# A change to a kernel

A Trainium2 kernel in Tile. Each change is traced through the code before it is run; then its result is given, and at the end why.

## The inputs

From the reference program:

~~~python
D_MODEL = 1024
BATCH = 1
SEQ = 1024
DEPTH = 2
N_A = max(1, DEPTH // 2)
N_B = DEPTH - N_A
D_CONV = D_MODEL
CONV_K = 3
N_HEADS = 16
HEAD_DIM = D_MODEL // N_HEADS
D_ATTN = N_HEADS * HEAD_DIM
Q_BLOCK = 128
EPS = 1e-6
kernel_name = "yoco_shortconv_stickbreaking_adaln"
_drawn_inputs = setup_inputs
def setup_inputs(seed: int = 0) -> dict:
    key = jax.random.key(seed)
    ks = jax.random.split(key, 20)
    D = D_MODEL
    nrm = lambda k, shape, s: jax.random.normal(k, shape, jnp.float32) * s
    return {
        "x": nrm(ks[0], (BATCH, SEQ, D), 1.0),
        "c": nrm(ks[1], (BATCH, D), 1.0),
        "a_mod_w": nrm(ks[2], (N_A, D, 3 * D), 0.02),
        "a_mod_b": nrm(ks[3], (N_A, 3 * D), 0.01),
        "a_norm_g": 1.0 + nrm(ks[4], (N_A, D), 0.02),
        "a_w_in": nrm(ks[5], (N_A, D, 4 * D_CONV), D ** -0.5),
        "a_conv_w": nrm(ks[6], (N_A, CONV_K, D_CONV), CONV_K ** -0.5),
        "a_w_out": nrm(ks[7], (N_A, D_CONV, D), D_CONV ** -0.5),
        "kv_mod_w": nrm(ks[8], (D, 2 * D), 0.02),
        "kv_mod_b": nrm(ks[9], (2 * D,), 0.01),
        "kv_norm_g": 1.0 + nrm(ks[10], (D,), 0.02),
        "w_kv": nrm(ks[11], (D, 2 * D_ATTN), D ** -0.5),
        "b_mod_w": nrm(ks[12], (N_B, D, 3 * D), 0.02),
        "b_mod_b": nrm(ks[13], (N_B, 3 * D), 0.01),
        "b_norm_g": 1.0 + nrm(ks[14], (N_B, D), 0.02),
        "b_w_qz": nrm(ks[15], (N_B, D, 2 * D_ATTN), D ** -0.5),
        "b_w_out": nrm(ks[16], (N_B, D_ATTN, D), D_ATTN ** -0.5),
        "final_norm_g": 1.0 + nrm(ks[17], (D,), 0.02),
    }
def setup_inputs(seed=0):
    import zlib
    import numpy as np
    out = dict(_drawn_inputs(seed))
    spreads = {}
    factors = {'a_mod_b': 3.91,
     'a_norm_g': 3.72,
     'kv_mod_b': 8.0,
     'kv_norm_g': 8.0,
     'b_mod_b': 8.0,
     'b_norm_g': 8.0,
     'final_norm_g': 2.885}
    for name, (base, spread) in spreads.items():
        noise = np.random.default_rng([zlib.crc32(name.encode()), seed]).standard_normal(out[name].shape)
        drawn = base * np.exp(spread * noise) if base else spread * noise
        out[name] = __import__('jax').numpy.asarray(drawn.astype(out[name].dtype))
    for name, factor in factors.items():
        out[name] = (out[name] * factor).astype(out[name].dtype)
    return out
~~~

## The kernel

This version passes the check below.

~~~python
import math
from contextlib import ExitStack
import concourse.bass as bass
import concourse.tile as tile
from concourse import mybir
from concourse._compat import with_exitstack
from concourse.masks import make_identity
F32 = mybir.dt.float32
F32R = mybir.dt.float32r
AF = mybir.ActivationFunctionType
ALU = mybir.AluOpType
AX = mybir.AxisListType.X
P = 128
D = 1024
T = 1024
KT = D // P
HALF = 512
NH = T // HALF
DH = 64
NPAIR = 8
EPS = 1e-6
LATE = 7
EARLY = 4
CHUNKS = ((0, 512), (512, 768), (768, 1024))
C_C, C_AB, C_KVB, C_BB, C_AG, C_KVG, C_BG, C_FG, C_CW = 0, 8, 32, 48, 72, 80, 88, 96, 104
@with_exitstack
def decoder_kernel(ctx, tc, vecs, xT, a_mod, kv_mod, b_mod, w_in, w_out_a, w_kv, w_qz, w_out_b, outT):
    nc = tc.nc
    PSUM = bass.MemoryType.PSUM
    const = ctx.enter_context(tc.tile_pool(name="const", bufs=1))
    wpool = ctx.enter_context(tc.tile_pool(name="wpool", bufs=1))
    xk = ctx.enter_context(tc.tile_pool(name="xk", bufs=16))
    dram = ctx.enter_context(tc.tile_pool(name="dram", bufs=1, space=bass.MemoryType.DRAM))
    psum = ctx.enter_context(tc.tile_pool(name="psum", bufs=1, space=PSUM))
    PS_BUFS = {"mm": 3, "z": 2, "tr": 2, "o": 1}
    seq = [0]
    def ps_tile(tag):
        return psum.tile([P, HALF], F32, name=f"ps_{tag}", tag=tag, bufs=PS_BUFS[tag])
    def ps_any():
        tags = ("mm", "z", "tr", "mm", "z", "tr", "mm")
        seq[0] += 1
        return ps_tile(tags[seq[0] % len(tags)])
    vec = const.tile([P, 128], F32, name="vec")
    nc.sync.dma_start(vec, vecs)
    zid = const.tile([P, T], F32, name="zid")
    nc.gpsimd.memset(zid[:, :T - P], 0.0)
    ident = zid[:, T - P:]
    make_identity(nc, ident)
    cs = const.tile([P, 8], F32, name="cs")
    nc.scalar.activation(cs, vec[:, C_C:C_C + 8], AF.Sigmoid)
    nc.vector.tensor_mul(cs, cs, vec[:, C_C:C_C + 8])
    x1_dram = dram.tile([KT, P, T], F32, name="x1_dram")
    og_dram = dram.tile([NPAIR, P, T], F32, name="og_dram")
    def raw_tile():
        return wpool.tile([P, KT * P], F32, name="raw", tag="raw", bufs=3)
    def column_sums(out, src):
        n = src.shape[1] // P
        for c0 in range(0, n, 4):
            w = min(4, n - c0)
            ps = ps_tile("o")
            for i in range(w):
                nc.tensor.transpose(ps[:, i * P:(i + 1) * P], src[:, (c0 + i) * P:(c0 + i + 1) * P], ident)
            nc.vector.tensor_reduce(out[:, c0:c0 + w], ps[:, :w * P].rearrange("p (n k) -> p n k", k=P), AX, ALU.add)
    def gemv(w, part, stage=None):
        acc = tmp.tile([P, D], F32, name="gacc", tag="gacc", bufs=1)
        width = D if stage else HALF
        for kt in range(KT):
            for c0 in range(0, D, width):
                raw = stage() if stage else tmp.tile([P, HALF], F32, name="graw", tag="graw", bufs=2)
                nc.sync.dma_start(raw, w[kt * P:(kt + 1) * P, part * D + c0:part * D + c0 + width])
                sl = slice(c0, c0 + width)
                if kt == 0:
                    nc.vector.tensor_scalar(acc[:, sl], raw, cs[:, 0:1], None, op0=ALU.mult)
                else:
                    nc.vector.scalar_tensor_tensor(acc[:, sl], raw, cs[:, kt:kt + 1], acc[:, sl],
                                                   op0=ALU.mult, op1=ALU.add)
        s = const.tile([P, 8], F32, name="gsum", tag="gsum", bufs=2)
        column_sums(s, acc)
        return s
    def mod_vec(w, part, bias_col, name, stage=None):
        s = gemv(w, part, stage)
        v = const.tile([P, 8], F32, name=name)
        nc.vector.tensor_add(v, s, vec[:, bias_col + 8 * part:bias_col + 8 * part + 8])
        return v
    def mod_gain(w, part, bias_col, g_col, name, stage=None):
        s = gemv(w, part, stage)
        v = const.tile([P, 8], F32, name=name)
        nc.vector.tensor_add(v, s, vec[:, bias_col + 8 * part:bias_col + 8 * part + 8])
        nc.vector.scalar_tensor_tensor(v, v, 1.0, vec[:, g_col:g_col + 8], op0=ALU.add, op1=ALU.mult)
        return v
    def load_weights(src, gain=None, hi_tag="whi", lo_tag="wlo", pool=None, bufs=2, stage=None):
        raw = (stage or raw_tile)()
        nc.sync.dma_start(raw, src)
        w = raw
        if gain is not None:
            w = raw_tile()
            nc.gpsimd.tensor_tensor(
                w.rearrange("p (k n) -> p k n", k=KT), raw.rearrange("p (k n) -> p k n", k=KT),
                gain.unsqueeze(2).broadcast_to([P, KT, P]), op=ALU.mult)
        hi = (pool or wpool).tile([P, KT * P], F32R, name="whi", tag=hi_tag, bufs=bufs)
        lo = (pool or wpool).tile([P, KT * P], F32R, name="wlo", tag=lo_tag, bufs=bufs)
        nc.scalar.activation(hi, w, AF.Copy)
        nc.gpsimd.tensor_tensor(lo, w, hi.bitcast(F32), op=ALU.subtract)
        return raw, hi, lo
    def shift_terms(raw, shift):
        acc = const.tile([P, P], F32, name="bacc", tag="bacc", bufs=3)
        nc.vector.tensor_scalar(acc, raw[:, 0:P], shift[:, 0:1], None, op0=ALU.mult)
        for kt in range(1, KT):
            nc.vector.scalar_tensor_tensor(
                acc, raw[:, kt * P:(kt + 1) * P], shift[:, kt:kt + 1], acc, op0=ALU.mult, op1=ALU.add)
        return acc
    def shift_bias(acc, tag):
        bias = const.tile([P, 1], F32, name="bias", tag="bias", bufs=8)
        ps = ps_tile(tag)
        nc.tensor.transpose(ps[:, :P], acc, ident)
        nc.vector.tensor_reduce(bias, ps[:, :P], AX, ALU.add)
        return bias
    def linear(ps, w, ah, al, sl, kts=range(KT)):
        hi, lo = w
        for kt in kts:
            wh, wl = hi[:, kt * P:(kt + 1) * P], lo[:, kt * P:(kt + 1) * P]
            nc.tensor.matmul(ps, lhsT=wh, rhs=ah[kt][:, sl], start=(kt == kts[0]), stop=False)
            nc.tensor.matmul(ps, lhsT=wh, rhs=al[kt][:, sl], start=False, stop=False)
            nc.tensor.matmul(ps, lhsT=wl, rhs=ah[kt][:, sl], start=False, stop=(kt == kts[-1]))
    def rms_scale(ssq, rbc, lo_t=0, hi_t=T):
        n = (hi_t - lo_t) // P
        v = const.tile([P, 8], F32, name="rv", tag="rv", bufs=2)[:, :n]
        y = const.tile([P, 8], F32, name="ry", tag="ry", bufs=2)[:, :n]
        t = const.tile([P, 8], F32, name="rt", tag="rt", bufs=2)[:, :n]
        column_sums(v, ssq[:, lo_t:hi_t])
        nc.vector.tensor_scalar(v, v, 1.0 / D, EPS, op0=ALU.mult, op1=ALU.add)
        I32 = mybir.dt.int32
        nc.vector.tensor_scalar(t.bitcast(I32), v.bitcast(I32), 1, None, op0=ALU.arith_shift_right)
        nc.vector.tensor_scalar(y.bitcast(I32), t.bitcast(I32), -1.0, float(0x5F3759DF), op0=ALU.mult, op1=ALU.add)
        for _ in range(3):
            nc.vector.tensor_mul(t, y, y)
            nc.vector.scalar_tensor_tensor(t, t, -0.5, v, op0=ALU.mult, op1=ALU.mult)
            nc.vector.scalar_tensor_tensor(y, t, 1.5, y, op0=ALU.add, op1=ALU.mult)
        for c0 in range(0, n, 4):
            pb = ps_tile("o")
            w = min(4, n - c0)
            for i in range(c0, c0 + w):
                nc.tensor.transpose(pb[:, (i - c0) * P:(i - c0 + 1) * P], y[:, i:i + 1].broadcast_to([P, P]), ident)
            nc.vector.tensor_copy(rbc[:, lo_t + c0 * P:lo_t + (c0 + w) * P], pb[:, :w * P])
    def halves():
        return [slice(h * HALF, (h + 1) * HALF) for h in range(NH)]
    def split(hi, lo, full, lo_eng):
        nc.scalar.activation(hi, full, AF.Copy)
        lo_eng.tensor_tensor(lo, full, hi.bitcast(F32), op=ALU.subtract)
    papw = ExitStack()
    yk = papw.enter_context(tc.tile_pool(name="yk", bufs=16))
    tmp = papw.enter_context(tc.tile_pool(name="tmpa", bufs=1))
    def stile():
        return tmp.tile([P, HALF], F32, name="s", tag="s", bufs=10)
    rbc_a = const.tile([P, T], F32, name="rbc", tag="rbc", bufs=1)
    def ytile():
        return yk.tile([P, T], F32, name="stage", tag="yk")
    M_B, M_C, M_U, M_Z = 0, 1, 2, 3
    gain_a = mod_gain(a_mod, 1, C_AB, C_AG, "gain_a", ytile)
    first = {m: load_weights(w_in[m * KT], stage=ytile) for m in (M_C, M_U)}
    xh, xl = [], []
    ssq = tmp.tile([P, T], F32, name="ssq", tag="ssq", bufs=1)
    for kt in range(KT):
        xr = ytile()
        nc.sync.dma_start(xr, xT[kt * P:(kt + 1) * P, :])
        h = xk.tile([P, T], F32R, name="xh", tag="xk")
        l = xk.tile([P, T], F32R, name="xl", tag="xk")
        nc.scalar.activation(h, xr, AF.Copy, scale=gain_a[:, kt:kt + 1])
        nc.vector.scalar_tensor_tensor(l, xr, gain_a[:, kt:kt + 1], h.bitcast(F32), op0=ALU.mult, op1=ALU.subtract)
        xh.append(h)
        xl.append(l)
        if kt == 0:
            nc.scalar.activation(ssq, xr, AF.Square)
        else:
            nc.scalar.activation(xr, xr, AF.Square)
            nc.gpsimd.tensor_tensor(ssq, ssq, xr, op=ALU.add)
    def lin(w):
        out = []
        for sl in halves():
            ps = ps_any()
            linear(ps, w, xh, xl, sl)
            out.append(ps)
        return out
    first = {m: (w[0], lin(w[1:])) for m, w in first.items()}
    rms_scale(ssq, rbc_a)
    shift_a = mod_vec(a_mod, 0, C_AB, "shift_a", ytile)
    PARTS = [("gate_a", a_mod, 2, C_AB, None), ("shift_kv", kv_mod, 0, C_KVB, None),
             ("gain_kv", kv_mod, 1, C_KVB, C_KVG), ("shift_b", b_mod, 0, C_BB, None),
             ("gain_b", b_mod, 1, C_BB, C_BG), ("gate_b", b_mod, 2, C_BB, None)]
    mods = {}
    yh, yl = [], []
    for j in range(KT):
        def proj(m):
            if j == 0 and m in first:
                raw, pss = first[m]
            else:
                w = load_weights(w_in[m * KT + j], stage=ytile if j == 0 else None)
                raw, pss = w[0], lin(w[1:])
            out = []
            for sl, ps in zip(halves(), pss):
                s = stile()
                nc.vector.tensor_mul(s, ps, rbc_a[:, sl])
                out.append(s)
            bias = shift_bias(shift_terms(raw, shift_a), "o")
            return out, bias
        def cw(i):
            c0 = C_CW + i * KT + j
            return vec[:, c0:c0 + 1]
        v = tmp.tile([P, 2 + T], F32, name="v", tag="v", bufs=2)
        nc.vector.memset(v[:, 0:2], 0.0)
        yh_j = yk.tile([P, T], F32R, name="yh", tag="yk")
        yl_j = yk.tile([P, T], F32R, name="yl", tag="yk")
        sc, bc = proj(M_C)
        for s in sc:
            nc.scalar.activation(s, s, AF.Identity, bias=bc)
        su, bu = proj(M_U)
        cvs = []
        for h in range(NH):
            o = h * HALF
            nc.vector.scalar_tensor_tensor(v[:, 2 + o:2 + o + HALF], su[h], bu, sc[h], op0=ALU.add, op1=ALU.mult)
            cv = stile()
            nc.scalar.activation(cv, v[:, 2 + o:2 + o + HALF], AF.Copy, scale=cw(2))
            nc.vector.scalar_tensor_tensor(cv, v[:, 1 + o:1 + o + HALF], cw(1), cv, op0=ALU.mult, op1=ALU.add)
            nc.vector.scalar_tensor_tensor(cv, v[:, o:o + HALF], cw(0), cv, op0=ALU.mult, op1=ALU.add)
            cvs.append(cv)
        sb, bb = proj(M_B)
        for h in range(NH):
            nc.vector.scalar_tensor_tensor(cvs[h], sb[h], bb, cvs[h], op0=ALU.add, op1=ALU.mult)
        sz, bz = proj(M_Z)
        for h, sl in enumerate(halves()):
            sg = stile()
            nc.scalar.activation(sg, sz[h], AF.Sigmoid, bias=bz)
            nc.vector.scalar_tensor_tensor(sg, sz[h], bz, sg, op0=ALU.add, op1=ALU.mult)
            nc.gpsimd.tensor_tensor(sg, sg, cvs[h], op=ALU.mult)
            split(yh_j[:, sl], yl_j[:, sl], sg, nc.gpsimd)
        yh.append(yh_j)
        yl.append(yl_j)
        if j < len(PARTS):
            name, w, part, bcol, gcol = PARTS[j]
            mods[name] = mod_vec(w, part, bcol, name) if gcol is None else mod_gain(w, part, bcol, gcol, name)
    x1h, x1l = [], []
    rbc_b = const.tile([P, T], F32, name="rbc", tag="rbc", bufs=1)
    ssq1 = tmp.tile([P, T], F32, name="ssq1", tag="ssq", bufs=1)
    for j in range(KT):
        w = load_weights(w_out_a[j])[1:]
        h_j = xk.tile([P, T], F32R, name="x1h", tag="xk")
        l_j = xk.tile([P, T], F32R, name="x1l", tag="xk")
        for sl in halves():
            xr = stile()
            nc.sync.dma_start(xr, xT[j * P:(j + 1) * P, sl])
            ps = ps_any()
            linear(ps, w, yh, yl, sl)
            nc.vector.scalar_tensor_tensor(xr, ps, mods["gate_a"][:, j:j + 1], xr, op0=ALU.mult, op1=ALU.add)
            split(h_j[:, sl], l_j[:, sl], xr, nc.gpsimd)
            nc.sync.dma_start(x1_dram[j, :, sl], xr)
            if j == 0:
                nc.scalar.activation(ssq1[:, sl], xr, AF.Square)
            else:
                sq = stile()
                nc.scalar.activation(sq, xr, AF.Square)
                nc.vector.tensor_add(ssq1[:, sl], ssq1[:, sl], sq)
            if j == KT - 1:
                rms_scale(ssq1, rbc_b, sl.start, sl.stop)
        x1h.append(h_j)
        x1l.append(l_j)
    papw.close()
    att = ctx.enter_context(tc.tile_pool(name="att", bufs=1, reuse_waits="tile"))
    sfx = [att.tile([P, T + 1], F32, name=f"sfx{i}") for i in range(3)]
    for t in sfx:
        nc.vector.memset(t[:, T:], 0.0)
    nrow = [0]
    def next_sfx():
        nrow[0] += 1
        return sfx[nrow[0] % 3]
    def scaled_proj(src, gain, shift, ps_get=lambda: ps_tile("mm")):
        raw, hi, lo = load_weights(src, gain)
        acc = shift_terms(raw, shift)
        out = []
        for sl in halves():
            ps = ps_get()
            linear(ps, (hi, lo), x1h, x1l, sl)
            t = att.tile([P, HALF], F32, name="pt", tag="pt", bufs=4)
            nc.vector.tensor_mul(t, ps, rbc_b[:, sl])
            out.append((sl, t))
        bias = shift_bias(acc, "mm")
        return out, bias
    def half(a):
        return slice(a * DH, (a + 1) * DH)
    def project_qkv(p):
        ps_get = ps_any if p == 0 else (lambda: ps_tile("mm"))
        def qk_tile(name):
            return att.tile([P, T], F32R, name=name, tag="qk", bufs=10)
        kl = qk_tile("kl")
        kh = [qk_tile("kh") for _ in range(2)]
        pts, bias = scaled_proj(w_kv[p], mods["gain_kv"], mods["shift_kv"], ps_get)
        for sl, t in pts:
            for a in range(2):
                own, oth = half(a), half(1 - a)
                nc.scalar.activation(kh[a][own, sl], t[own], AF.Identity, bias=bias[own])
                nc.vector.scalar_tensor_tensor(kl[own, sl], t[own], bias[own], kh[a][own, sl].bitcast(F32),
                                               op0=ALU.add, op1=ALU.subtract)
                nc.sync.dma_start(kh[a][oth, sl].bitcast(F32), kh[a][own, sl].bitcast(F32))
        qq = [qk_tile("qq") for _ in range(2)]
        pts, bias = scaled_proj(w_qz[p], mods["gain_b"], mods["shift_b"], ps_get)
        for sl, t in pts:
            for a in range(2):
                own, oth = half(a), half(1 - a)
                nc.scalar.activation(qq[a][own, sl], t[own], AF.Identity, bias=bias[own])
                nc.vector.scalar_tensor_tensor(qq[a][oth, sl], t[own], bias[own], qq[a][own, sl].bitcast(F32),
                                               op0=ALU.add, op1=ALU.subtract)
        heads = [(kh[a], kl, qq[a]) for a in range(2)]
        pts, bias = scaled_proj(w_kv[NPAIR + p], mods["gain_kv"], mods["shift_kv"], ps_get)
        vv = []
        for sl, t in pts:
            nc.scalar.activation(t, t, AF.Identity, bias=bias)
            ps = ps_tile("tr")
            for i in range(4):
                nc.tensor.transpose(ps[:, i * P:(i + 1) * P], t[:, i * P:(i + 1) * P], ident)
            v = att.tile([P, 4, 4, DH], F32R, name="vv", tag="vv", bufs=4)
            src = ps.rearrange("p (b a d) -> p b a d", b=4, a=2)
            nc.scalar.activation(v[:, :, 0::3, :], src, AF.Copy)
            nc.vector.tensor_tensor(v[:, :, 1:3, :], src, v[:, :, 0::3, :].bitcast(F32), op=ALU.subtract)
            vv.append(v)
        return heads, vv
    SC = 1.0 / math.sqrt(DH)
    def attention(p, heads, vv):
        o = att.tile([P, T], F32, name="o", tag="o", bufs=2)
        for a in range(2):
            kh, kl, qq = heads[a]
            own, oth = half(a), half(1 - a)
            for g in range(4):
                if g % 2 == 0:
                    ops = ps_tile("o")
                ocol = (g % 2) * 2 * P
                first = True
                sf = [next_sfx() for _ in range(2)]
                for c in reversed(range(g // 2 + 1)):
                    c0 = c * HALF
                    rows = []
                    for r in range(2):
                        i = 2 * g + r
                        n = (i + 1) * P
                        w = min(HALF, n - c0)
                        qs = slice(i * P, (i + 1) * P)
                        zps = ps_tile("z")
                        nc.tensor.matmul(zps[:, :w], lhsT=qq[:, qs], rhs=kh[:, c0:c0 + w], start=True, stop=False)
                        nc.tensor.matmul(zps[:, :w], lhsT=qq[own, qs], rhs=kl[own, c0:c0 + w], start=False, stop=True)
                        b = att.tile([P, HALF], F32, name="b", tag="b", bufs=6)
                        s0 = T - n + c0
                        om = sf[r][:, s0:s0 + w]
                        nc.scalar.activation(om, zps[:, :w], AF.Sigmoid, scale=-SC)
                        nc.scalar.activation(b[:, :w], zps[:, :w], AF.Sigmoid, scale=SC)
                        rev = om[:, ::-1]
                        nc.vector.tensor_tensor_scan(rev, rev, zid[:, s0:s0 + w][:, ::-1], sf[r][:, s0 + w:s0 + w + 1],
                                                     op0=ALU.mult, op1=ALU.add)
                        nc.gpsimd.tensor_tensor(b[:, :w], b[:, :w], sf[r][:, s0 + 1:s0 + w + 1], op=ALU.mult)
                        rows.append(b)
                    for jp in reversed(range(2 * c, min(2 * c + 2, g + 1))):
                        last = jp == g
                        w = 384 if last else 512
                        tp = ps_tile("tr")
                        blocks = [(2 * jp, 0), (2 * jp, 1)] + ([(2 * jp + 1, 1)] if last else [(2 * jp + 1, 0), (2 * jp + 1, 1)])
                        for s, (jb, r) in enumerate(blocks):
                            nc.tensor.transpose(tp[:, s * P:(s + 1) * P], rows[r][:, jb * P - c0:(jb + 1) * P - c0], ident)
                        ah = att.tile([P, HALF], F32R, name="ah", tag="ah", bufs=2)
                        al = att.tile([P, HALF], F32R, name="al", tag="al", bufs=2)
                        nc.scalar.activation(ah[:, :w], tp[:, :w], AF.Copy)
                        nc.vector.tensor_tensor(al[:, :w], tp[:, :w], ah[:, :w].bitcast(F32), op=ALU.subtract)
                        for jj in range(2):
                            jb = 2 * jp + jj
                            vs = vv[jb // 4][:, jb % 4, 2 * a:2 * a + 2, :].rearrange("p a d -> p (a d)")
                            if last and jj == 1:
                                rs, cols = slice(2 * P, 3 * P), slice(ocol + P, ocol + 2 * P)
                            else:
                                rs, cols = slice(jj * 2 * P, (jj + 1) * 2 * P), slice(ocol, ocol + 2 * P)
                            end = jp == 0 and jj == 1
                            nc.tensor.matmul(ops[:, cols], lhsT=vs, rhs=ah[:, rs], start=first, stop=False)
                            nc.tensor.matmul(ops[:, cols], lhsT=vs, rhs=al[:, rs], start=False, stop=end)
                            first = False
                if g % 2 == 1:
                    sl = slice((g // 2) * HALF, (g // 2 + 1) * HALF)
                    nc.scalar.activation(o[own, sl], ops[oth, :], AF.Copy)
                    nc.vector.tensor_add(o[own, sl], ops[own, :], o[own, sl])
        return o
    def silu_z(p):
        pts, bias = scaled_proj(w_qz[NPAIR + p], mods["gain_b"], mods["shift_b"])
        for sl, t in pts:
            sg = att.tile([P, HALF], F32, name="sgb", tag="pt", bufs=4)
            nc.scalar.activation(sg, t, AF.Sigmoid, bias=bias)
            nc.vector.scalar_tensor_tensor(t, t, bias, sg, op0=ALU.add, op1=ALU.mult)
        return pts
    def gate(p, o, pts):
        for sl, t in pts:
            nc.gpsimd.tensor_tensor(o[:, sl], o[:, sl], t, op=ALU.mult)
    cur = project_qkv(0)
    for p in range(NPAIR):
        o = attention(p, *cur)
        if p + 1 < NPAIR:
            cur = project_qkv(p + 1)
            if p < LATE:
                gate(p, o, silu_z(p))
            nc.sync.dma_start(og_dram[p], o)
    for p in range(LATE, NPAIR - 1):
        pts = silu_z(p)
        r = raw_tile()
        nc.sync.dma_start(r, og_dram[p])
        gate(p, r, pts)
        nc.sync.dma_start(og_dram[p], r)
    sz = silu_z(NPAIR - 1)
    def og_split(full):
        h = xk.tile([P, T], F32R, name="oh", tag="xk")
        l = xk.tile([P, T], F32R, name="ol", tag="xk")
        split(h, l, full, nc.vector)
        oh.append(h)
        ol.append(l)
    def residual(j):
        x2 = att.tile([P, T], F32, name="x2", tag="qk", bufs=10)
        nc.sync.dma_start(x2, x1_dram[j])
        return x2
    def add_out(x2, j, sl, w, kts):
        ps = ps_any()[:, :sl.stop - sl.start]
        linear(ps, w, oh, ol, sl, kts)
        nc.vector.scalar_tensor_tensor(x2[:, sl], ps, mods["gate_b"][:, j:j + 1], x2[:, sl], op0=ALU.mult, op1=ALU.add)
    oh, ol = [], []
    for p in range(NPAIR - 1):
        r = raw_tile()
        nc.sync.dma_start(r, og_dram[p])
        og_split(r)
    x2 = []
    for j in range(EARLY):
        w = load_weights(w_out_b[j])[1:]
        x2.append(residual(j))
        for sl in halves():
            add_out(x2[j], j, sl, w, range(NPAIR - 1))
    gate(NPAIR - 1, o, sz)
    og_split(o)
    _, hi, lo = load_weights(w_out_b[:, :, (KT - 1) * P:].rearrange("j p n -> p j n"))
    last_w = (hi, lo)
    ssq2 = att.tile([P, T], F32, name="ssq2", tag="o", bufs=2)
    rbc_c = const.tile([P, T], F32, name="rbc", tag="rbc", bufs=1)
    def squares(j, sl):
        if j == 0:
            nc.scalar.activation(ssq2[:, sl], x2[j][:, sl], AF.Square)
        else:
            w = sl.stop - sl.start
            sq = att.tile([P, HALF], F32, name="sq2", tag="pt", bufs=4)
            nc.scalar.activation(sq[:, :w], x2[j][:, sl], AF.Square)
            nc.vector.tensor_add(ssq2[:, sl], ssq2[:, sl], sq[:, :w])
        nc.scalar.activation(x2[j][:, sl], x2[j][:, sl], AF.Copy, scale=vec[:, C_FG + j:C_FG + j + 1])
    for j in range(EARLY):
        for sl in halves():
            ps = ps_any()
            k = slice(j * P, (j + 1) * P)
            nc.tensor.matmul(ps, lhsT=last_w[0][:, k], rhs=oh[KT - 1][:, sl], start=True, stop=False)
            nc.tensor.matmul(ps, lhsT=last_w[0][:, k], rhs=ol[KT - 1][:, sl], start=False, stop=False)
            nc.tensor.matmul(ps, lhsT=last_w[1][:, k], rhs=oh[KT - 1][:, sl], start=False, stop=True)
            nc.vector.scalar_tensor_tensor(x2[j][:, sl], ps, mods["gate_b"][:, j:j + 1], x2[j][:, sl],
                                           op0=ALU.mult, op1=ALU.add)
            squares(j, sl)
    def finish(sl, last):
        rms_scale(ssq2, rbc_c, sl.start, sl.stop)
        for j in range(KT):
            eng = nc.vector if last and j % 3 != 2 else nc.gpsimd
            eng.tensor_tensor(x2[j][:, sl], x2[j][:, sl], rbc_c[:, sl], op=ALU.mult)
            nc.sync.dma_start(outT[j * P:(j + 1) * P, sl], x2[j][:, sl])
    ws = {}
    for c, (a, b) in enumerate(CHUNKS):
        sl = slice(a, b)
        for j in range(EARLY, KT):
            if c == 0:
                ws[j] = load_weights(w_out_b[j], None, "vv", "vv", att, 4)[1:] if j >= KT - 2 else load_weights(w_out_b[j])[1:]
                x2.append(residual(j))
            add_out(x2[j], j, sl, ws[j], range(KT))
            squares(j, sl)
        finish(sl, c == len(CHUNKS) - 1)
def kernel(**inputs):
    import numpy as np
    import concourse.bacc as bacc
    from concourse.bass_utils import run_bass_kernel_spmd
    g = {k: np.asarray(v) for k, v in inputs.items()}
    def cols(v):
        return v.reshape(-1, P).T
    def tiles(w):
        n = w.shape[1]
        return np.ascontiguousarray(w.reshape(KT, P, n // P, P).transpose(2, 1, 0, 3)).reshape(n // P, P, KT * P)
    vecs = np.concatenate([
        cols(g["c"]), cols(g["a_mod_b"]), cols(g["kv_mod_b"]), cols(g["b_mod_b"]), cols(g["a_norm_g"]),
        cols(g["kv_norm_g"]), cols(g["b_norm_g"]), cols(g["final_norm_g"]), cols(g["a_conv_w"]),
    ], axis=1)
    arrays = {
        "vecs": np.ascontiguousarray(vecs),
        "xT": np.ascontiguousarray(g["x"][0].T),
        "a_mod": np.ascontiguousarray(g["a_mod_w"][0]),
        "kv_mod": np.ascontiguousarray(g["kv_mod_w"]),
        "b_mod": np.ascontiguousarray(g["b_mod_w"][0]),
        "w_in": tiles(g["a_w_in"][0]),
        "w_out_a": tiles(g["a_w_out"][0]),
        "w_kv": tiles(g["w_kv"]),
        "w_qz": tiles(g["b_w_qz"][0]),
        "w_out_b": tiles(g["b_w_out"][0]),
    }
    nc = bacc.Bacc("TRN2", target_bir_lowering=False, num_devices=1)
    args = [nc.dram_tensor(k, a.shape, mybir.dt.from_np(a.dtype), kind="ExternalInput").ap()
            for k, a in arrays.items()]
    out = nc.dram_tensor("outT", (D, T), F32, kind="ExternalOutput").ap()
    with tile.TileContext(nc, schedule_with_timeline_sim=True) as tc:
        decoder_kernel(tc, *args, out)
    r = run_bass_kernel_spmd(nc, [arrays], core_ids=[0])
    return np.ascontiguousarray(r.results[0]["outT"].T)[None]
~~~

## The check

Each version is built for the chip and then run in the instruction-level simulator with its race detector on. The run must end, and the outputs must be finite and agree with the reference within bounds. A version can fail by a data race, a semaphore race, a deadlock, NaN or inf, wrong values, a read of memory that it has not written, or a refusal by the build. The simulator fills memory that was never written with NaN and refuses most reads of bytes that still belong to an earlier tile. Tile gives a tile its slot at its first write; tiles of one tag take their slots in the order in which the code first writes them, while other ready work may be reordered; a deadlock over slots is found when the kernel is built.

## Change 1, to the kernel above

~~~diff
--- before.py
+++ after.py
@@ -19,7 +19,7 @@
 DH = 64
 NPAIR = 8
 EPS = 1e-6
-LATE = 7
+SPILL = NPAIR - 2
 EARLY = 4
 CHUNKS = ((0, 512), (512, 768), (768, 1024))
 C_C, C_AB, C_KVB, C_BB, C_AG, C_KVG, C_BG, C_FG, C_CW = 0, 8, 32, 48, 72, 80, 88, 96, 104
@@ -32,25 +32,25 @@
     xk = ctx.enter_context(tc.tile_pool(name="xk", bufs=16))
     dram = ctx.enter_context(tc.tile_pool(name="dram", bufs=1, space=bass.MemoryType.DRAM))
     psum = ctx.enter_context(tc.tile_pool(name="psum", bufs=1, space=PSUM))
-    PS_BUFS = {"mm": 3, "z": 2, "tr": 2, "o": 1}
+    PS_BUFS = {"mm": 2, "z": 2, "tr": 2, "o": 2}
     seq = [0]
     def ps_tile(tag):
         return psum.tile([P, HALF], F32, name=f"ps_{tag}", tag=tag, bufs=PS_BUFS[tag])
     def ps_any():
-        tags = ("mm", "z", "tr", "mm", "z", "tr", "mm")
+        tags = ("mm", "z", "tr")
         seq[0] += 1
         return ps_tile(tags[seq[0] % len(tags)])
     vec = const.tile([P, 128], F32, name="vec")
     nc.sync.dma_start(vec, vecs)
-    zid = const.tile([P, T], F32, name="zid")
-    nc.gpsimd.memset(zid[:, :T - P], 0.0)
-    ident = zid[:, T - P:]
+    zid = const.tile([P, HALF + P], F32, name="zid")
+    nc.gpsimd.memset(zid[:, :HALF], 0.0)
+    ident = zid[:, HALF:]
     make_identity(nc, ident)
     cs = const.tile([P, 8], F32, name="cs")
     nc.scalar.activation(cs, vec[:, C_C:C_C + 8], AF.Sigmoid)
     nc.vector.tensor_mul(cs, cs, vec[:, C_C:C_C + 8])
     x1_dram = dram.tile([KT, P, T], F32, name="x1_dram")
-    og_dram = dram.tile([NPAIR, P, T], F32, name="og_dram")
+    og_dram = [dram.tile([NPAIR, P, T], F32, name=f"og_{part}") for part in ("hi", "lo")]
     def raw_tile():
         return wpool.tile([P, KT * P], F32, name="raw", tag="raw", bufs=3)
     def column_sums(out, src):
@@ -88,19 +88,22 @@
         nc.vector.tensor_add(v, s, vec[:, bias_col + 8 * part:bias_col + 8 * part + 8])
         nc.vector.scalar_tensor_tensor(v, v, 1.0, vec[:, g_col:g_col + 8], op0=ALU.add, op1=ALU.mult)
         return v
+    def split(hi, lo, full, lo_eng):
+        nc.scalar.activation(hi, full, AF.Copy)
+        lo_eng.tensor_tensor(lo, full, hi.bitcast(F32), op=ALU.subtract)
     def load_weights(src, gain=None, hi_tag="whi", lo_tag="wlo", pool=None, bufs=2, stage=None):
         raw = (stage or raw_tile)()
         nc.sync.dma_start(raw, src)
-        w = raw
-        if gain is not None:
+        hi = (pool or wpool).tile([P, KT * P], F32R, name="whi", tag=hi_tag, bufs=bufs)
+        lo = (pool or wpool).tile([P, KT * P], F32R, name="wlo", tag=lo_tag, bufs=bufs)
+        if gain is None:
+            split(hi, lo, raw, nc.gpsimd)
+        else:
             w = raw_tile()
-            nc.gpsimd.tensor_tensor(
+            nc.vector.tensor_tensor(
                 w.rearrange("p (k n) -> p k n", k=KT), raw.rearrange("p (k n) -> p k n", k=KT),
                 gain.unsqueeze(2).broadcast_to([P, KT, P]), op=ALU.mult)
-        hi = (pool or wpool).tile([P, KT * P], F32R, name="whi", tag=hi_tag, bufs=bufs)
-        lo = (pool or wpool).tile([P, KT * P], F32R, name="wlo", tag=lo_tag, bufs=bufs)
-        nc.scalar.activation(hi, w, AF.Copy)
-        nc.gpsimd.tensor_tensor(lo, w, hi.bitcast(F32), op=ALU.subtract)
+            split(hi, lo, w, nc.gpsimd)
         return raw, hi, lo
     def shift_terms(raw, shift):
         acc = const.tile([P, P], F32, name="bacc", tag="bacc", bufs=3)
@@ -122,7 +125,7 @@
             nc.tensor.matmul(ps, lhsT=wh, rhs=ah[kt][:, sl], start=(kt == kts[0]), stop=False)
             nc.tensor.matmul(ps, lhsT=wh, rhs=al[kt][:, sl], start=False, stop=False)
             nc.tensor.matmul(ps, lhsT=wl, rhs=ah[kt][:, sl], start=False, stop=(kt == kts[-1]))
-    def rms_scale(ssq, rbc, lo_t=0, hi_t=T):
+    def rms_columns(ssq, lo_t=0, hi_t=T):
         n = (hi_t - lo_t) // P
         v = const.tile([P, 8], F32, name="rv", tag="rv", bufs=2)[:, :n]
         y = const.tile([P, 8], F32, name="ry", tag="ry", bufs=2)[:, :n]
@@ -136,17 +139,19 @@
             nc.vector.tensor_mul(t, y, y)
             nc.vector.scalar_tensor_tensor(t, t, -0.5, v, op0=ALU.mult, op1=ALU.mult)
             nc.vector.scalar_tensor_tensor(y, t, 1.5, y, op0=ALU.add, op1=ALU.mult)
+        return y
+    def rms_rows(y, rbc, lo_t=0, hi_t=T):
+        n = (hi_t - lo_t) // P
         for c0 in range(0, n, 4):
             pb = ps_tile("o")
             w = min(4, n - c0)
             for i in range(c0, c0 + w):
                 nc.tensor.transpose(pb[:, (i - c0) * P:(i - c0 + 1) * P], y[:, i:i + 1].broadcast_to([P, P]), ident)
             nc.vector.tensor_copy(rbc[:, lo_t + c0 * P:lo_t + (c0 + w) * P], pb[:, :w * P])
+    def rms_scale(ssq, rbc, lo_t=0, hi_t=T):
+        rms_rows(rms_columns(ssq, lo_t, hi_t), rbc, lo_t, hi_t)
     def halves():
         return [slice(h * HALF, (h + 1) * HALF) for h in range(NH)]
-    def split(hi, lo, full, lo_eng):
-        nc.scalar.activation(hi, full, AF.Copy)
-        lo_eng.tensor_tensor(lo, full, hi.bitcast(F32), op=ALU.subtract)
     papw = ExitStack()
     yk = papw.enter_context(tc.tile_pool(name="yk", bufs=16))
     tmp = papw.enter_context(tc.tile_pool(name="tmpa", bufs=1))
@@ -157,7 +162,7 @@
         return yk.tile([P, T], F32, name="stage", tag="yk")
     M_B, M_C, M_U, M_Z = 0, 1, 2, 3
     gain_a = mod_gain(a_mod, 1, C_AB, C_AG, "gain_a", ytile)
-    first = {m: load_weights(w_in[m * KT], stage=ytile) for m in (M_C, M_U)}
+    first = {M_C: load_weights(w_in[M_C * KT], stage=ytile)}
     xh, xl = [], []
     ssq = tmp.tile([P, T], F32, name="ssq", tag="ssq", bufs=1)
     for kt in range(KT):
@@ -170,10 +175,12 @@
         xh.append(h)
         xl.append(l)
         if kt == 0:
+            first[M_U] = load_weights(w_in[M_U * KT], stage=ytile)
             nc.scalar.activation(ssq, xr, AF.Square)
         else:
             nc.scalar.activation(xr, xr, AF.Square)
             nc.gpsimd.tensor_tensor(ssq, ssq, xr, op=ALU.add)
+    first[M_B] = load_weights(w_in[M_B * KT], None, "yk", "yk", yk, 16, ytile)
     def lin(w):
         out = []
         for sl in halves():
@@ -181,9 +188,12 @@
             linear(ps, w, xh, xl, sl)
             out.append(ps)
         return out
-    first = {m: (w[0], lin(w[1:])) for m, w in first.items()}
-    rms_scale(ssq, rbc_a)
+    for m in (M_C, M_U):
+        first[m] = first[m][0], lin(first[m][1:])
+    y_a = rms_columns(ssq)
     shift_a = mod_vec(a_mod, 0, C_AB, "shift_a", ytile)
+    rms_rows(y_a, rbc_a)
+    first[M_B] = first[M_B][0], lin(first[M_B][1:])
     PARTS = [("gate_a", a_mod, 2, C_AB, None), ("shift_kv", kv_mod, 0, C_KVB, None),
              ("gain_kv", kv_mod, 1, C_KVB, C_KVG), ("shift_b", b_mod, 0, C_BB, None),
              ("gain_b", b_mod, 1, C_BB, C_BG), ("gate_b", b_mod, 2, C_BB, None)]
@@ -235,8 +245,8 @@
             split(yh_j[:, sl], yl_j[:, sl], sg, nc.gpsimd)
         yh.append(yh_j)
         yl.append(yl_j)
-        if j < len(PARTS):
-            name, w, part, bcol, gcol = PARTS[j]
+        if 1 <= j < 1 + len(PARTS):
+            name, w, part, bcol, gcol = PARTS[j - 1]
             mods[name] = mod_vec(w, part, bcol, name) if gcol is None else mod_gain(w, part, bcol, gcol, name)
     x1h, x1l = [], []
     rbc_b = const.tile([P, T], F32, name="rbc", tag="rbc", bufs=1)
@@ -272,47 +282,67 @@
     def next_sfx():
         nrow[0] += 1
         return sfx[nrow[0] % 3]
-    def scaled_proj(src, gain, shift, ps_get=lambda: ps_tile("mm")):
+    def prepared(src, gain, shift):
         raw, hi, lo = load_weights(src, gain)
-        acc = shift_terms(raw, shift)
-        out = []
-        for sl in halves():
-            ps = ps_get()
-            linear(ps, (hi, lo), x1h, x1l, sl)
-            t = att.tile([P, HALF], F32, name="pt", tag="pt", bufs=4)
-            nc.vector.tensor_mul(t, ps, rbc_b[:, sl])
-            out.append((sl, t))
-        bias = shift_bias(acc, "mm")
-        return out, bias
+        return (hi, lo), shift_bias(shift_terms(raw, shift), "mm")
+    def projected(w, sl, ps_get=lambda: ps_tile("mm"), rbc=None):
+        ps = ps_get()
+        linear(ps, w, x1h, x1l, sl)
+        if rbc is None:
+            return ps
+        t = att.tile([P, HALF], F32, name="pt", tag="sz", bufs=3)
+        nc.vector.tensor_mul(t, ps, rbc[:, sl])
+        return t
     def half(a):
         return slice(a * DH, (a + 1) * DH)
+    def normalise(sl):
+        for kt in range(KT):
+            x = att.tile([P, HALF], F32, name="xn", tag="b", bufs=6)
+            nc.sync.dma_start(x, x1_dram[kt, :, sl])
+            nc.vector.tensor_mul(x, x, rbc_b[:, sl])
+            split(x1h[kt][:, sl], x1l[kt][:, sl], x, nc.gpsimd)
     def project_qkv(p):
         ps_get = ps_any if p == 0 else (lambda: ps_tile("mm"))
         def qk_tile(name):
             return att.tile([P, T], F32R, name=name, tag="qk", bufs=10)
+        def move(dst, src):
+            nc.sync.dma_start(dst.bitcast(F32), src.bitcast(F32))
+        def evacuate(src, bias, hi, lo):
+            nc.scalar.activation(hi, src, AF.Identity, bias=bias)
+            nc.vector.scalar_tensor_tensor(lo, src, bias, hi.bitcast(F32), op0=ALU.add, op1=ALU.subtract)
+        A, B = half(0), half(1)
         kl = qk_tile("kl")
         kh = [qk_tile("kh") for _ in range(2)]
-        pts, bias = scaled_proj(w_kv[p], mods["gain_kv"], mods["shift_kv"], ps_get)
-        for sl, t in pts:
-            for a in range(2):
-                own, oth = half(a), half(1 - a)
-                nc.scalar.activation(kh[a][own, sl], t[own], AF.Identity, bias=bias[own])
-                nc.vector.scalar_tensor_tensor(kl[own, sl], t[own], bias[own], kh[a][own, sl].bitcast(F32),
-                                               op0=ALU.add, op1=ALU.subtract)
-                nc.sync.dma_start(kh[a][oth, sl].bitcast(F32), kh[a][own, sl].bitcast(F32))
+        def keys(sl, t, bias):
+            evacuate(t, bias, kh[0][:, sl], kl[:, sl])
+            move(kh[1][A, sl], kh[0][B, sl])
+            move(kh[1][B, sl], kh[0][B, sl])
+            move(kh[0][B, sl], kh[0][A, sl])
         qq = [qk_tile("qq") for _ in range(2)]
-        pts, bias = scaled_proj(w_qz[p], mods["gain_b"], mods["shift_b"], ps_get)
-        for sl, t in pts:
-            for a in range(2):
-                own, oth = half(a), half(1 - a)
-                nc.scalar.activation(qq[a][own, sl], t[own], AF.Identity, bias=bias[own])
-                nc.vector.scalar_tensor_tensor(qq[a][oth, sl], t[own], bias[own], qq[a][own, sl].bitcast(F32),
-                                               op0=ALU.add, op1=ALU.subtract)
-        heads = [(kh[a], kl, qq[a]) for a in range(2)]
-        pts, bias = scaled_proj(w_kv[NPAIR + p], mods["gain_kv"], mods["shift_kv"], ps_get)
+        def queries(sl, t, bias):
+            ql = att.tile([P, HALF], F32, name="ql", tag="pt", bufs=2).bitcast(F32R)
+            evacuate(t, bias, qq[0][:, sl], ql)
+            move(qq[1][B, sl], qq[0][B, sl])
+            move(qq[1][A, sl], ql[B])
+            move(qq[0][B, sl], ql[A])
+        kw, kb = prepared(w_kv[p], mods["gain_kv"], mods["shift_kv"])
+        if p == 0:
+            qw, qb = prepared(w_qz[p], mods["gain_b"], mods["shift_b"])
+            for sl in halves():
+                keys(sl, projected(kw, sl, ps_any, rbc_b), kb)
+                queries(sl, projected(qw, sl, ps_any, rbc_b), qb)
+                normalise(sl)
+        else:
+            for sl in halves():
+                keys(sl, projected(kw, sl), kb)
+            qw, qb = prepared(w_qz[p], mods["gain_b"], mods["shift_b"])
+            for sl in halves():
+                queries(sl, projected(qw, sl), qb)
+        vw, vb = prepared(w_kv[NPAIR + p], mods["gain_kv"], mods["shift_kv"])
         vv = []
-        for sl, t in pts:
-            nc.scalar.activation(t, t, AF.Identity, bias=bias)
+        for sl in halves():
+            t = att.tile([P, HALF], F32, name="vt", tag="pt", bufs=2)
+            nc.scalar.activation(t, projected(vw, sl, ps_get), AF.Identity, bias=vb)
             ps = ps_tile("tr")
             for i in range(4):
                 nc.tensor.transpose(ps[:, i * P:(i + 1) * P], t[:, i * P:(i + 1) * P], ident)
@@ -321,7 +351,7 @@
             nc.scalar.activation(v[:, :, 0::3, :], src, AF.Copy)
             nc.vector.tensor_tensor(v[:, :, 1:3, :], src, v[:, :, 0::3, :].bitcast(F32), op=ALU.subtract)
             vv.append(v)
-        return heads, vv
+        return [(kh[a], kl, qq[a]) for a in range(2)], vv
     SC = 1.0 / math.sqrt(DH)
     def attention(p, heads, vv):
         o = att.tile([P, T], F32, name="o", tag="o", bufs=2)
@@ -351,7 +381,8 @@
                         nc.scalar.activation(om, zps[:, :w], AF.Sigmoid, scale=-SC)
                         nc.scalar.activation(b[:, :w], zps[:, :w], AF.Sigmoid, scale=SC)
                         rev = om[:, ::-1]
-                        nc.vector.tensor_tensor_scan(rev, rev, zid[:, s0:s0 + w][:, ::-1], sf[r][:, s0 + w:s0 + w + 1],
+                        z0 = HALF + P - w if s0 + w == T else 0
+                        nc.vector.tensor_tensor_scan(rev, rev, zid[:, z0:z0 + w][:, ::-1], sf[r][:, s0 + w:s0 + w + 1],
                                                      op0=ALU.mult, op1=ALU.add)
                         nc.gpsimd.tensor_tensor(b[:, :w], b[:, :w], sf[r][:, s0 + 1:s0 + w + 1], op=ALU.mult)
                         rows.append(b)
@@ -383,12 +414,15 @@
                     nc.vector.tensor_add(o[own, sl], ops[own, :], o[own, sl])
         return o
     def silu_z(p):
-        pts, bias = scaled_proj(w_qz[NPAIR + p], mods["gain_b"], mods["shift_b"])
-        for sl, t in pts:
-            sg = att.tile([P, HALF], F32, name="sgb", tag="pt", bufs=4)
-            nc.scalar.activation(sg, t, AF.Sigmoid, bias=bias)
-            nc.vector.scalar_tensor_tensor(t, t, bias, sg, op0=ALU.add, op1=ALU.mult)
-        return pts
+        w, bias = prepared(w_qz[NPAIR + p], mods["gain_b"], mods["shift_b"])
+        out = []
+        for sl in halves():
+            ps = projected(w, sl)
+            t = att.tile([P, HALF], F32, name="sgb", tag="sz", bufs=3)
+            nc.scalar.activation(t, ps, AF.Sigmoid, bias=bias)
+            nc.vector.scalar_tensor_tensor(t, ps, bias, t, op0=ALU.add, op1=ALU.mult)
+            out.append((sl, t))
+        return out
     def gate(p, o, pts):
         for sl, t in pts:
             nc.gpsimd.tensor_tensor(o[:, sl], o[:, sl], t, op=ALU.mult)
@@ -396,16 +430,17 @@
     for p in range(NPAIR):
         o = attention(p, *cur)
         if p + 1 < NPAIR:
+            sz = silu_z(p)
+            gate(p, o, sz)
+            if p < SPILL:
+                for sl, t in sz:
+                    nc.scalar.activation(t.bitcast(F32R), o[:, sl], AF.Copy)
+                    nc.gpsimd.tensor_tensor(o[:, sl].bitcast(F32R), o[:, sl], t, op=ALU.subtract)
+                    nc.sync.dma_start(og_dram[0][p, :, sl], t)
+                    nc.sync.dma_start(og_dram[1][p, :, sl], o[:, sl])
+            else:
+                o_before = o
             cur = project_qkv(p + 1)
-            if p < LATE:
-                gate(p, o, silu_z(p))
-            nc.sync.dma_start(og_dram[p], o)
-    for p in range(LATE, NPAIR - 1):
-        pts = silu_z(p)
-        r = raw_tile()
-        nc.sync.dma_start(r, og_dram[p])
-        gate(p, r, pts)
-        nc.sync.dma_start(og_dram[p], r)
     sz = silu_z(NPAIR - 1)
     def og_split(full):
         h = xk.tile([P, T], F32R, name="oh", tag="xk")
@@ -422,20 +457,24 @@
         linear(ps, w, oh, ol, sl, kts)
         nc.vector.scalar_tensor_tensor(x2[:, sl], ps, mods["gate_b"][:, j:j + 1], x2[:, sl], op0=ALU.mult, op1=ALU.add)
     oh, ol = [], []
-    for p in range(NPAIR - 1):
-        r = raw_tile()
-        nc.sync.dma_start(r, og_dram[p])
-        og_split(r)
+    ws = [load_weights(w_out_b[0])[1:]]
+    for p in range(SPILL):
+        for parts, src, name in ((oh, og_dram[0], "oh"), (ol, og_dram[1], "ol")):
+            t = xk.tile([P, T], F32R, name=name, tag="xk")
+            nc.sync.dma_start(t.bitcast(F32), src[p])
+            parts.append(t)
     x2 = []
     for j in range(EARLY):
-        w = load_weights(w_out_b[j])[1:]
+        if j > 0:
+            ws.append(load_weights(w_out_b[j])[1:])
         x2.append(residual(j))
         for sl in halves():
-            add_out(x2[j], j, sl, w, range(NPAIR - 1))
+            add_out(x2[j], j, sl, ws[j], range(SPILL))
+    og_split(o_before)
     gate(NPAIR - 1, o, sz)
     og_split(o)
-    _, hi, lo = load_weights(w_out_b[:, :, (KT - 1) * P:].rearrange("j p n -> p j n"))
-    last_w = (hi, lo)
+    last_w = {kt: load_weights(w_out_b[:, :, kt * P:(kt + 1) * P].rearrange("j p n -> p j n"))[1:]
+              for kt in range(SPILL, KT)}
     ssq2 = att.tile([P, T], F32, name="ssq2", tag="o", bufs=2)
     rbc_c = const.tile([P, T], F32, name="rbc", tag="rbc", bufs=1)
     def squares(j, sl):
@@ -443,7 +482,7 @@
             nc.scalar.activation(ssq2[:, sl], x2[j][:, sl], AF.Square)
         else:
             w = sl.stop - sl.start
-            sq = att.tile([P, HALF], F32, name="sq2", tag="pt", bufs=4)
+            sq = att.tile([P, HALF], F32, name="sq2", tag="sz", bufs=3)
             nc.scalar.activation(sq[:, :w], x2[j][:, sl], AF.Square)
             nc.vector.tensor_add(ssq2[:, sl], ssq2[:, sl], sq[:, :w])
         nc.scalar.activation(x2[j][:, sl], x2[j][:, sl], AF.Copy, scale=vec[:, C_FG + j:C_FG + j + 1])
@@ -451,9 +490,11 @@
         for sl in halves():
             ps = ps_any()
             k = slice(j * P, (j + 1) * P)
-            nc.tensor.matmul(ps, lhsT=last_w[0][:, k], rhs=oh[KT - 1][:, sl], start=True, stop=False)
-            nc.tensor.matmul(ps, lhsT=last_w[0][:, k], rhs=ol[KT - 1][:, sl], start=False, stop=False)
-            nc.tensor.matmul(ps, lhsT=last_w[1][:, k], rhs=oh[KT - 1][:, sl], start=False, stop=True)
+            for kt in range(SPILL, KT):
+                hi, lo = last_w[kt]
+                nc.tensor.matmul(ps, lhsT=hi[:, k], rhs=oh[kt][:, sl], start=(kt == SPILL), stop=False)
+                nc.tensor.matmul(ps, lhsT=hi[:, k], rhs=ol[kt][:, sl], start=False, stop=False)
+                nc.tensor.matmul(ps, lhsT=lo[:, k], rhs=oh[kt][:, sl], start=False, stop=(kt == KT - 1))
             nc.vector.scalar_tensor_tensor(x2[j][:, sl], ps, mods["gate_b"][:, j:j + 1], x2[j][:, sl],
                                            op0=ALU.mult, op1=ALU.add)
             squares(j, sl)
~~~

### Trace

1. The hunks in order:
- `LATE` goes and `SPILL = 6` comes.
- PSUM tags become mm/z/tr/o = 2/2/2/2, and `ps_any` cycles over three tags.
- `zid` shrinks to 640 columns, with `ident` at 512:640.
- `og_dram` becomes two DRAM tiles.
- `split` moves up, and the gain multiply moves from GpSimd to Vector.
- `rms_scale` is cut into `rms_columns` and `rms_rows`.
- `first` gains M_B, with raw, hi and lo in "yk". M_U loads inside the `kt == 0` trip.
- `rms_rows` runs after `shift_a`, and `PARTS` is indexed by j-1.
- `scaled_proj` becomes `prepared`/`projected`. `normalise` rewrites `x1h`/`x1l`.
- Keys and queries are evacuated at 128 partitions and moved by DMA. Tags become "sz" 3 and "pt" 2.
- The scan takes `z0`. `silu_z` reads PSUM directly.
- Gate and spill come before the next projection, and `o_before` stays in SBUF.
- The tail uses kt 0..5 early, then kt 6 and 7 through a dict `last_w`.

2. PSUM: 2+2+2+2 = 8 banks of 2 KiB, exactly the eight the Trainium skill gives in its PSUM page. Before `rms_rows`, `lin` holds C and U: seq 1..4 gives z, tr, mm, z. M_B takes seq 5 and 6, tr and mm. Six tiles fill the six slots of the three tags. Can anything need a seventh before one frees? `column_sums`, `rms_rows` and `shift_bias(..., "o")` use "o" only. `proj(M_C)` multiplies its two by `rbc_a`, then U, then B, and only then does M_Z call `lin`. No cycle.

3. "yk", 16 slots: raw C, raw U, eight `xr`, then raw/hi/lo of M_B and eight gemv stages. Held into j = 0: three. The gemv stages free at each accumulate, and raw M_Z makes four. `yh_0`, `yl_0` are first written at the end of j = 0. After j = 7 sixteen are held, all `yh`/`yl`, and the M_B tiles were last read at or before j = 0. "whi"/"wlo" hold C and U only, so M_Z reuses one after `lin(C)`. This closes.

4. `rms_columns` returns `y`, tag "ry" with 2 slots. Only "gsum", "gacc" and "yk" tiles come between it and `rms_rows`. `rbc_a` is written before its first reader in `proj`. `PARTS`: j = 1..6 gives all six, and `gate_a` (j = 1) exists before the w_out_a loop.

5. The scan's zero operand. For i = 0: n = 128, w = 128, s0 = 896, s0 + w = 1024, z0 = 512, so identity only. For i = 3: w = 512, z0 = 128, giving 384 zeros and then identity. For i = 7, c = 1: n = 1024, c0 = 512, w = 512, s0 = 512, z0 = 128. For c = 0: s0 = 0, s0 + w = 512, z0 = 0, columns 0..511 all zero by `memset(zid[:, :HALF], 0.0)`. For i = 4, c = 1: w = 128, z0 = 512; c = 0: s0 = 384, sum 896, z0 = 0. Values equal the old ones.

6. SBUF in the attention phase, in bytes per partition, with 32-byte padding.
- const: vec 512, zid 2560, cs 32, rbc 4096, gsum 64, bacc 1536, bias 256, rv/ry/rt 192, eight mods 256 = 9504.
- wpool: 7 × 4096 = 28672. xk: 65536.
- att: sfx 3 × 4128 = 12384, qk 40960, pt 4096, sz 6144, vv 16384, o 8192, b 12288, ah and al 8192 = 108640.

The total is 212352. The Trainium skill's SBUF page gives about 208 KiB usable, about 212,800, so roughly 450 remain. The former total was 211840 (zid +1536, "pt"/"sz" -2048). Growth is 512 bytes. It fits, narrowly. The front phase has yk 65536, s 20480, v 8256, ssq, gacc and graw 12288 = 106560, which is less than att.

7. Keys. `evacuate` writes `kh[0]` on 128 partitions: A = K0 hi, B = K1 hi; `kl` gets both lows. The moves are `kh[1][A]` ← `kh[0][B]`, `kh[1][B]` ← `kh[0][B]`, then `kh[0][B]` ← `kh[0][A]`. The last overwrites bytes that two DMAs and the Vector subtract read. Sharing a queue would not order the last move after the Vector subtract. Every one is an access to a Tile tile in program order, so the write-after-read edges are recorded and get semaphores. Result: both halves of `kh[a]` hold head a's high part.

8. Queries. `qq[0]` = hi for both, `ql` = lo for both. `qq[1][B]` = hi1, `qq[1][A]` = `ql[B]` = lo1, and then `qq[0][B]` = `ql[A]` = lo0, after `qq[0][B]` was copied. The matmul reads `qq[:, qs]` against `kh`, then `qq[own]` against `kl[own]`: the same three products. `ql` is a F32 tile written through a F32R view, so it is rounded before being moved as bits.

9. `normalise`: for half 0, K and Q matmuls read `x1h[:, 0:512]` unnormalised and their outputs are scaled by `rbc_b`. Then x = `x1_dram` × `rbc_b` is split over the same columns, and half 1 repeats. Does any reader see the wrong version? V of p = 0 and every later projection pass `rbc=None` and come after both halves. The "b" slots rotate six deep and free at the subtract. `rbc_b` is complete, and `x1_dram` was written in full. Scaling happens once everywhere, and the residual still reads unnormalised `x1_dram`.

10. Small pools. "sz" 3: `projected(..., rbc_b)` tiles are consumed at once. `silu_z` holds two until gate and spill. `silu_z(7)` holds two until `gate(NPAIR - 1, ...)`, ahead of `squares`. "pt" 2: `ql` then `vt`, short-lived. "raw" 3: raw and w of K free after `shift_terms` and `split`, before Q needs more. "whi" 2: K and Q at p = 0 both held, V first written after them. "mm" 2: `shift_bias` releases before projection, and each projected bank is drained by ACT then Vector, ordered by Tile's bank tracking. "o" 2: `o_before` and o of p = 7; `ssq2` follows `og_split(o_before)`.

11. Operand rules. `evacuate` and `silu_z` give Vector one PSUM tensor plus SBUF scalars, and GpSimd touches SBUF only in `gate`, `split` and the spill subtract. The gain multiply on Vector has two SBUF inputs, both from partition 0, so the two-quadrant warning does not apply.

12. Spill. After gating, `t.bitcast(F32R)` takes rounded o, and `o - t` gives lo in place. Both halves are stored for p = 0..5 before the `oh`/`ol` loads. Those 12 tiles plus two `og_split` pairs make 16 in xk, whose former tenants end with `silu_z(7)`.

13. Tail. Early matmuls cover kt 0..5. `last_w[6]`, `last_w[7]` take both "whi" slots after `ws[3]`, and `oh[6]`, `oh[7]` are `o_before` and o. The start flag is at kt 6 and the stop at 7. All eight terms enter once. `ws = {}` rebinds after the list's last use, and j = 4, 5 take the slots once the EARLY loop has finished. "qk": eight x2 tiles in ten slots, with the first four fitting in the five not held by pair 7.

14. Weighing: no slot cycle, missing writer or wrong index appeared. The riskiest new access is the in-place rewrite of `x1h`/`x1l`, closed by `normalise(sl)` standing after both projections of that half, with V using none of `rbc_b`. The residual doubt is the narrow margin of step 6. The forecast is that the version passes.

Verdict before the run: it passes the check (chance of passing: 83 in 100).

### Result

The version passed the check.

## Why change 1 passed

A near version was refused by the build:

~~~text
ValueError: I-3915: Engine Pool is invalid for TensorScalarPtr instruction. Must be DVE. A scalar_tensor_tensor runs only on the Vector engine (DVE), and the compiler refuses the program. Use nc.vector.scalar_tensor_tensor
  line 422, in decoder_kernel: cur = project_qkv(0)
  line 314, in project_qkv: pts, bias = scaled_proj(w_kv[p], mods["gain_kv"], mods["shift_kv"], ps_get, rbc)
  line 287, in scaled_proj: raw, hi, lo = load_weights(src, gain)
  line 106, in load_weights: nc.gpsimd.scalar_tensor_tensor(lo[:, k], raw[:, k], g, hi[:, k].bitcast(F32),
~~~

From that version to this one (the hunks that bear on the fault; 10 others are left out):

~~~diff
--- before.py
+++ after.py
@@ -100,10 +100,9 @@
             split(hi, lo, raw, nc.gpsimd)
         else:
-            for kt in range(KT):
-                k = slice(kt * P, (kt + 1) * P)
-                g = gain[:, kt:kt + 1]
-                nc.scalar.activation(hi[:, k], raw[:, k], AF.Copy, scale=g)
-                nc.gpsimd.scalar_tensor_tensor(lo[:, k], raw[:, k], g, hi[:, k].bitcast(F32),
-                                               op0=ALU.mult, op1=ALU.subtract)
+            w = raw_tile()
+            nc.vector.tensor_tensor(
+                w.rearrange("p (k n) -> p k n", k=KT), raw.rearrange("p (k n) -> p k n", k=KT),
+                gain.unsqueeze(2).broadcast_to([P, KT, P]), op=ALU.mult)
+            split(hi, lo, w, nc.gpsimd)
         return raw, hi, lo
     def shift_terms(raw, shift):
~~~

The easiest break is the gained branch of `load_weights`. The near version formed the low part there with `nc.gpsimd.scalar_tensor_tensor(lo[:, k], raw[:, k], g, ...)`. The build stopped at that line on the first projection with I-3915: the instruction must be on DVE, because a `scalar_tensor_tensor` runs only on the Vector engine. That rule comes from the message.

This version separates the two operations. `nc.vector.tensor_tensor` multiplies `raw` by the broadcast gain into `w`, and `split(hi, lo, w, nc.gpsimd)` subtracts with a plain `tensor_tensor`. GpSimd therefore gets no scalar-pointer form. The kernel before change 1 already ran both the multiply and the subtract as `nc.gpsimd.tensor_tensor` and passed, so it is the split into plain operations that removes the refusal, and moving the multiply to Vector is not required for it. The subtrahend `hi` is rounded from the same `w`, so `hi` plus `lo` still stands for the gained weight. Whether the near version holds any later fault is not run.

On a chip. No chip run of this version is shown, and a pass in the simulator leaves that open.

The trace in hindsight. Step 11 came nearest: it checked memories and quadrants of the new operands, but never asked which opcodes GpSimd accepts.

False details:
- Step 4, "Only "gsum", "gacc" and "yk" tiles": `shift_a` and "o" banks of `column_sums` also come between.
- Step 10, "each projected bank is drained by ACT then Vector": at p = 0 Vector alone drains keys and queries, and ACT alone drains every V bank.
- Step 11, "only in `gate`, `split` and the spill subtract": attention's `b` multiply and `finish` also use GpSimd.
- Step 11, "give Vector one PSUM tensor plus SBUF scalars": the `scalar_tensor_tensor` in `evacuate` and in `silu_z` also reads an SBUF tensor (`hi`, `t`), and at p = 0 the source of `evacuate` is itself the SBUF tile from `projected`. No Vector instruction there has two PSUM tensors, so the conclusion stands.

Step 6 recounts to 212352 bytes, a narrow margin under about 208 KiB, and the build settles that doubt. The pass also settles, for the simulator, the rewrite of `x1h`/`x1l` in step 9.

To carry over. When a fused multiply-subtract is moved between engines or unfused, check that each resulting opcode is allowed on its engine: `scalar_tensor_tensor` only on Vector, while plain `tensor_tensor` on SBUF operands built on GpSimd here.
